# A change to a kernel

A Trainium2 kernel in Tile. Each change is traced through the code before it is run; then its result is given, and at the end why.

## The inputs

From the reference program:

~~~python
D_MODEL = 2048
BATCH = 1
SEQ = 256
DEPTH = 1
N_MEM = 256
NORM_EPS = 1e-6
SSD_WIDTH = D_MODEL // 2
SSD_HEAD_DIM = 64
SSD_HEADS = SSD_WIDTH // SSD_HEAD_DIM
SSD_GROUPS = 2
SSD_HEADS_PER_GROUP = SSD_HEADS // SSD_GROUPS
SSD_STATE = 128
SSD_CONV = 4
SSD_CHUNK = 128
SSD_CONV_DIM = SSD_WIDTH + 2 * SSD_GROUPS * SSD_STATE
SSD_IN = SSD_WIDTH + SSD_CONV_DIM + SSD_HEADS
RWKV_WIDTH = D_MODEL - SSD_WIDTH
RWKV_HEAD_DIM = 64
RWKV_HEADS = RWKV_WIDTH // RWKV_HEAD_DIM
RWKV_DECAY_RANK = 96
RWKV_AAA_RANK = 96
RWKV_GATE_RANK = 256
RWKV_IN = 3 * RWKV_WIDTH + RWKV_DECAY_RANK + RWKV_AAA_RANK + RWKV_GATE_RANK
RWKV_LN_EPS = 64e-5
MIX_WIDTH = SSD_WIDTH + RWKV_WIDTH
D_IN = SSD_IN + RWKV_IN
XATTN_HEADS = 4
XATTN_HEAD_DIM = D_MODEL // XATTN_HEADS
D_FF = 4 * D_MODEL
N_Q_HEADS = 16
N_KV_HEADS = 2
HEAD_DIM = 64
Q_PER_KV = N_Q_HEADS // N_KV_HEADS
WINDOW = 128
BLOCK = 128
ATTN_WIDTH = N_Q_HEADS * HEAD_DIM
KV_WIDTH = N_KV_HEADS * HEAD_DIM
SSM_GROUP = 16
def setup_inputs(seed=0):
    out = dict(first_inputs(seed))
    for name, value in second_inputs(seed + 1).items():
        if name != "x":
            out[name + "_2"] = value
    return out
def setup_inputs(seed=0):
    import zlib
    import numpy as np
    out = dict(_drawn_inputs(seed))
    spreads = {}
    factors = {'ssd_conv_b': 5.883,
     'ssd_norm_g': 4.377,
     'rwkv_w2': 6.392,
     'rwkv_a0': 3.647,
     'rwkv_k_k': 4.021,
     'rwkv_k_a': 2.707,
     'rwkv_ln_w': 7.649,
     'rwkv_ln_b': 8.0,
     'norm_x_g': 8.0,
     'norm_mem_g': 8.0,
     'norm_ffn_g': 2.973,
     'attn_norm_g_2': 6.805,
     'b_in_2': 4.392,
     'attn_sinks_2': 17.051,
     'ssm_a_re_2': 64.0,
     'ssm_a_im_2': 30.192,
     'ssm_log_dt_2': 37.48,
     'ssm_b_re_2': 41.376,
     'ssm_b_im_2': 46.216,
     'ssm_c_re_2': 42.456,
     'ssm_c_im_2': 42.584,
     'b_glu_2': 8.0,
     'ffn_norm_g_2': 3.642,
     'conv_b_2': 5.382,
     'final_norm_g_2': 7.755}
    for name, (base, spread) in spreads.items():
        noise = np.random.default_rng([zlib.crc32(name.encode()), seed]).standard_normal(out[name].shape)
        drawn = base * np.exp(spread * noise) if base else spread * noise
        out[name] = __import__('jax').numpy.asarray(drawn.astype(out[name].dtype))
    for name, factor in factors.items():
        out[name] = (out[name] * factor).astype(out[name].dtype)
    return out
~~~

## The kernel

This version passes the check below. Parts that the changes do not touch are left out, as marked.

~~~python
import math
from contextlib import ExitStack
import numpy as np
import concourse.bass as bass
import concourse.tile as tile
from concourse import mybir
from concourse._compat import with_exitstack
F32 = mybir.dt.float32
F32R = mybir.dt.float32r
I32 = mybir.dt.int32
AF = mybir.ActivationFunctionType
ALU = mybir.AluOpType
AX = mybir.AxisListType
P = 128
S = 256
D = 2048
EPS = 1e-6
K0 = math.exp(-0.5)
RAW, AHEAD = 3, 4
NG, NM, NX = 42, 35, 6
NT, T2, NTM, KB = 6, 6, 8, 3
NMM, NMB, NMC = 4, 5, 7
WIDE = {"w_in": 8, "wk": 8, "w1": 16, "w2a": 4, "w2b": 4, "w2c": 2, "w_out2": 4, "w_up": 22, "w_da": 4, "w_db": 4}
LIVE, OL, LAT, XS = 4, 4, 0.28, 1.0
VM, VT, XM = 2, 1, 8
_rw = [(n, i) for i in range(8) for n in "krv"]
_sd = [("bc", i) for i in range(4)] + [("xs", i) for i in range(8)] + [("z", i) for i in range(8)]
IN_TILES = [("pw", 0), ("pa", 0), ("pg", 0), ("pg", 1)]
for _r, _s in zip(range(0, 24, 4), (None, 0, 4, 8, 12, 16)):
    IN_TILES += _rw[_r:_r + 4] + ([] if _s is None else _sd[_s:_s + 4])
def _blocks(widths, k):
    out, off = [], 0
    nk = k // P
    for w in widths:
        units, kc = [], 1024 // w
        for c in range(0, nk, kc):
            n = min(kc, nk - c)
            units.append((c, n, off))
            off += P * n * w
        out.append((w, units))
    return out, off
def _flat(w, widths):
    k = w.shape[0]
    nk = k // P
    parts, col = [], 0
    for width in widths:
        blk, kc = w[:, col:col + width].reshape(nk, P, width), 1024 // width
        for c in range(0, nk, kc):
            parts.append(np.ascontiguousarray(blk[c:c + kc].transpose(1, 0, 2)).reshape(-1))
        col += width
    return np.concatenate(parts)
CUT_D = [512] * 3 + [256, 128, 128]
CUT_IN = [512] + [256] * 20 + [512]
CUT_K = [256] * 8
CUT_O = [256] * 8
SEQ = [("w_in", range(len(CUT_IN))), ("wk", range(len(CUT_K))), ("wv", range(4)), ("w_outa", range(len(CUT_O))), ("w_outb", range(len(CUT_O))), ("wq", range(4)), ("wo", range(4)),
       ("w1", range(6)), ("w2a", range(4)), ("w1", range(6, 11)), ("w2b", range(4)),
       ("w1", range(11, 16)), ("w2c", range(len(CUT_D))), ("w_in2", range(12)), ("w_ba", range(4)),
       ("w_glu", range(2)), ("w_bs", range(4)), ("w_out2", range(4)), ("w_up", range(11)), ("w_da", range(4)),
       ("w_up", range(11, 22)), ("w_db", range(len(CUT_D)))]
WIDTHS = {
    "w_in": CUT_IN,
    "wk": CUT_K, "wv": [512] * 4, "w_outa": CUT_O, "w_outb": CUT_O, "wq": [512] * 4, "wo": [512] * 4,
    "w1": [512] * 16, "w2a": [512] * 4, "w2b": [512] * 4, "w2c": CUT_D,
    "w_in2": [512] * 11 + [256],
    "w_glu": [512] * 2, "w_ba": [512] * 4, "w_bs": [512] * 4, "w_out2": [512] * 4,
    "w_up": [512] * 22, "w_da": [512] * 4, "w_db": CUT_D,
}
KDIM = {
    "w_in": D, "wk": D, "wv": D, "w_outa": 1024, "w_outb": 1024, "wq": D, "wo": D, "w1": D, "w2a": 3072, "w2b": 2560, "w2c": 2560,
    "w_in2": D, "w_glu": 512, "w_ba": 1024, "w_bs": 512, "w_out2": D, "w_up": D, "w_da": 2816, "w_db": 2816,
}
VECS = [
    ("norm_mix_g", 16), ("norm_mem_g", 16), ("norm_x_g", 16), ("norm_ffn_g", 16), ("final_norm_g", 16),
    ("attn_norm_g_2", 16), ("ffn_norm_g_2", 16), ("final_norm_g_2", 16),
    ("mu_pw", 1), ("mu_pa", 1), ("mu_pg", 2), ("mu_r", 8), ("mu_k", 8), ("mu_v", 8),
    ("w0", 8), ("a0", 8), ("k_k", 8), ("k_a", 8), ("r_k", 8), ("ln_w", 8), ("ln_b", 8),
    ("conv_w", 48), ("conv_b", 12), ("ssd_d", 8), ("ssd_norm_g", 8),
    ("b_q", 8), ("b_k", 1), ("b_v", 1), ("b_u", 4), ("b_ga", 16), ("b_gs", 16),
    ("a_re", 16), ("a_im", 16), ("log_dt", 16), ("ssm_d", 4), ("b_glu", 8),
    ("conv2_w", 132), ("conv2_b", 44),
    ("dt_bias", 16), ("a_log", 16), ("sinks", 16),
]
VOFF, _o = {}, 0
for _n, _c in VECS:
    VOFF[_n] = _o
    _o += _c
NVEC = _o
def _cols(v):
    v = np.asarray(v).reshape(-1)
    n = -(-v.size // P) * P
    if n != v.size:
        v = np.concatenate([v, np.zeros(n - v.size, v.dtype)])
    return v.reshape(-1, P).T
def _consts():
    i = np.arange(P)
    cc = {}
    cc["ident"] = np.eye(P)
    le = (i[:, None] <= i[None, :]).astype(np.float32)
    lt = (i[:, None] < i[None, :]).astype(np.float32)
    cc["mk"] = np.concatenate([le, lt], 1)
    bo = np.kron(np.eye(2), np.ones((64, 64)))
    cc["bones"] = bo
    cc["bone2"] = np.kron(np.eye(2), np.ones((64, 1)))
    s = np.arange(2 * P)
    dist = i[:, None] + P - s[None, :]
    cc["dist"] = np.where((dist >= 0) & (dist < P), dist, 1e33)
    slopes = (2.0 ** (-8.0 * np.arange(1, 17, dtype=np.float32) / 16)).astype(np.float32)
    cc["nslope"] = np.tile(-slopes[None, :], (P, 1))
    return {k: np.ascontiguousarray(v, dtype=np.float32) for k, v in cc.items()}
CONSTS = _consts()
COFF, _o = {}, 0
for _n, _v in CONSTS.items():
    COFF[_n] = _o
    _o += _v.shape[1]
NCONST = _o
def host(inputs):
    a = {k: np.asarray(v) for k, v in inputs.items()}
    sq = {k: (v[0] if v.ndim > 1 and v.shape[0] == 1 else v) for k, v in a.items()}
    out = {}
    def tok(x):
        return np.ascontiguousarray(x.T.reshape(16, P, S).transpose(1, 0, 2)).reshape(P, 16 * S)
    out["x"] = tok(sq["x"])
    out["mem"] = tok(sq["mem"])
    w = sq["w_in"]
    z = lambda n: np.zeros((D, n), w.dtype)
    rb = 2576
    tile_of = lambda o, i: w[:, o + i * P:o + (i + 1) * P]
    src = {"pg": rb + 3264, "r": rb, "k": rb + 1024, "v": rb + 2048, "bc": 2048, "xs": 1024, "z": 0}
    cols = [np.concatenate([w[:, rb + 3072:rb + 3168], w[:, 2560:2576], z(16)], 1),
            np.concatenate([w[:, rb + 3168:rb + 3264], z(32)], 1)]
    cols += [tile_of(src[n], i) for n, i in IN_TILES[2:]]
    out["w_in"] = _flat(np.concatenate(cols, 1), WIDTHS["w_in"])
    for n, src in (("wk", "xattn_wk"), ("wv", "xattn_wv"), ("wq", "xattn_wq"), ("wo", "xattn_wo"), ("w1", "ffn_w1"),
                   ("w_out2", "w_out_2"), ("w_bs", "w_branch_ssm_2")):
        out[n] = _flat(sq[src], WIDTHS[n])
    out["w_outa"] = _flat(sq["w_out"][:1024], WIDTHS["w_outa"])
    out["w_outb"] = _flat(sq["w_out"][1024:], WIDTHS["w_outb"])
    out["w2a"] = _flat(sq["ffn_w2"][:3072], WIDTHS["w2a"])
    out["w2b"] = _flat(sq["ffn_w2"][3072:5632], WIDTHS["w2b"])
    out["w2c"] = _flat(sq["ffn_w2"][5632:], WIDTHS["w2c"])
    hperm = np.concatenate([np.concatenate([np.arange(h * 64, h * 64 + 64), np.arange((h + 8) * 64, (h + 8) * 64 + 64)])
                            for h in range(8)])
    w = sq["w_in_2"]
    b = sq["b_in_2"]
    out["w_in2"] = _flat(np.concatenate([w[:, 1024:1792], w[:, hperm], w[:, 1792:]], 1), WIDTHS["w_in2"])
    g = sq["w_glu_2"]
    bg = sq["b_glu_2"]
    gl, bgl = [], []
    for i in range(4):
        for o in (0, 512):
            gl.append(g[:, o + i * P:o + (i + 1) * P])
            bgl.append(bg[o + i * P:o + (i + 1) * P])
    out["w_glu"] = _flat(np.concatenate(gl, 1), WIDTHS["w_glu"])
    out["w_ba"] = _flat(sq["w_branch_attn_2"][hperm], WIDTHS["w_ba"])
    w = sq["w_up_2"]
    cols = []
    for i in range(22):
        cols += [w[:, 5632 + 256 * i:5632 + 256 * (i + 1)], w[:, 256 * i:256 * (i + 1)]]
    out["w_up"] = _flat(np.concatenate(cols, 1), WIDTHS["w_up"])
    out["w_da"] = _flat(sq["w_down_2"][:2816], WIDTHS["w_da"])
    out["w_db"] = _flat(sq["w_down_2"][2816:], WIDTHS["w_db"])
    mu = sq["rwkv_mu"]
    rep = lambda v: np.tile(np.asarray(v).reshape(1, -1), (P, 1))
    cw = sq["ssd_conv_w"].reshape(4, 1536)
    cb = sq["ssd_conv_b"]
    xperm = np.concatenate([np.arange(1024, 1536), np.arange(0, 1024)])
    vec = {n: _cols(sq[n]) for n in ("norm_mix_g", "norm_mem_g", "norm_x_g", "norm_ffn_g", "final_norm_g", "attn_norm_g_2",
                                     "ffn_norm_g_2", "final_norm_g_2", "ssd_norm_g")}
    vec.update(
        mu_pw=_cols(mu[3072:3168]), mu_pa=_cols(mu[3168:3264]), mu_pg=_cols(mu[3264:3520]),
        mu_r=_cols(mu[:1024]), mu_k=_cols(mu[1024:2048]), mu_v=_cols(mu[2048:3072]),
        conv_w=np.concatenate([_cols(cw[j][xperm]) for j in range(4)], 1), conv_b=_cols(cb[xperm]),
        ssd_d=_cols(np.repeat(sq["ssd_d"], 64)),
        b_q=_cols(b[:1024][hperm]), b_k=_cols(b[1024:1152]), b_v=_cols(b[1152:1280]), b_u=_cols(b[1280:1792]),
        b_ga=_cols(b[1792:3840]), b_gs=_cols(b[3840:5888]),
        a_re=_cols(sq["ssm_a_re_2"]), a_im=_cols(sq["ssm_a_im_2"]), log_dt=_cols(np.repeat(sq["ssm_log_dt_2"], 64)),
        ssm_d=_cols(sq["ssm_d_2"]), b_glu=_cols(np.concatenate(bgl)),
        conv2_w=np.concatenate([_cols(sq["conv_w_2"][j]) for j in range(3)], 1), conv2_b=_cols(sq["conv_b_2"]),
        dt_bias=rep(sq["ssd_dt_bias"]), a_log=rep(sq["ssd_a_log"]), sinks=rep(sq["attn_sinks_2"]),
    )
    for n in ("w0", "a0", "k_k", "k_a", "r_k", "ln_w", "ln_b"):
        vec[n] = _cols(sq["rwkv_" + n])
    out["vec"] = np.ascontiguousarray(np.concatenate([vec[n] for n, _ in VECS], 1))
    out["cst"] = np.concatenate(list(CONSTS.values()), 1)
    lora = np.stack([np.pad(sq["rwkv_w2"], ((0, 32), (0, 0))), np.pad(sq["rwkv_a2"], ((0, 32), (0, 0))),
                     sq["rwkv_g2"][:P], sq["rwkv_g2"][P:]], 1)
    out["lora"] = np.ascontiguousarray(lora.reshape(P, 4, 8, P).transpose(2, 0, 1, 3)).reshape(8, P, 4 * P)
    lane = np.arange(P)[:, None, None] % 32 // 8
    c, i = np.arange(8)[None, :, None], np.arange(32)[None, None, :]
    out["eye32"] = np.ascontiguousarray((i == 4 * c + lane).astype(np.float32)).reshape(P, 256)
    bl = np.zeros((2, P, 4, P), np.float32)
    cl = np.zeros((2, P, 16, 32), np.float32)
    for r, (bn, cn) in enumerate((("ssm_b_re_2", "ssm_c_re_2"), ("ssm_b_im_2", "ssm_c_im_2"))):
        bb, cc = sq[bn], sq[cn]
        for gg in range(32):
            i, e = gg // 2, gg % 2
            bl[r, 32 * (i % 4) + 16 * e:32 * (i % 4) + 16 * e + 16, i // 4, 64 * e:64 * e + 64] = bb[gg].T
            cl[r, 64 * e:64 * e + 64, i, 16 * e:16 * e + 16] = cc[gg].T
    out["s5b"] = np.ascontiguousarray(bl.transpose(1, 0, 2, 3)).reshape(P, -1)
    out["s5c"] = np.ascontiguousarray(cl.transpose(1, 0, 2, 3)).reshape(P, -1)
    return out
class Meter:
    FIXED = {"pe": 0.03, "dve": 0.07, "act": 0.09, "pool": 0.27}
    RATE = {"pe": 0.00167, "dve": 0.00105, "act": 0.00085, "pool": 0.00193}
    def __init__(self):
        self.clk = dict.fromkeys(self.FIXED, 0.0)
        self.t = 0.0
    def now(self):
        return self.clk["pe"]
    def charge(self, kind, n, dtype=F32):
        cost = self.FIXED[kind] + self.RATE[kind] * n if dtype == F32 else 0.000419 * n
        start = max(self.clk[kind], self.now())
        self.clk[kind] = start + cost
        self.t = max(self.t, start) + cost + LAT
class Metered:
    def __init__(self, meter, kind, eng):
        self.meter, self.kind, self.eng = meter, kind, eng
    def __getattr__(self, name):
        f = getattr(self.eng, name)
        if name == "dma_start":
            return f
        def call(o, *a, **k):
            self.meter.charge(self.kind, math.prod(o.shape[1:]), a[0].dtype if name == "matmul" else F32)
            return f(o, *a, **k)
        return call
class Engines:
    def __init__(self, nc, meter):
        self.sync = nc.sync
        self.vector, self.scalar = Metered(meter, "dve", nc.vector), Metered(meter, "act", nc.scalar)
        self.gpsimd, self.tensor = Metered(meter, "pool", nc.gpsimd), Metered(meter, "pe", nc.tensor)
class Late:
    def __init__(self, items, start):
        self.items, self.start = items, start
    def __getitem__(self, k):
        return self.items[self.start + k]
class Rows(dict):
    def __init__(self, net):
        super().__init__()
        self.net = net
    def __missing__(self, name):
        while name not in self:
            assert self.net.sides
            self.net.step(True)
        return self[name]
class Net:
    def __init__(self, ctx, tc, io):
        self.meter = Meter()
        self.tc, self.nc, self.io, self.ctx = tc, Engines(tc.nc, self.meter), io, ctx
        pool = lambda name, bufs, **k: ctx.enter_context(tc.tile_pool(name=name, bufs=bufs, **k))
# ... lines 251 to 257 left out
        self.mp = self.mctx.enter_context(tc.tile_pool(name="m", bufs=NM, side="right"))
        self.tp = pool("tmp", NT)
        self.sp = pool("small", 8)
        self.banks(NMM, "a")
        self.ready, self.raws, self.nraw, self.nunit = [], {}, 0, 0
        self.units, self.dmas = [], []
# ... lines 264 to 272 left out
    def banks(self, n, phase):
        if phase != "a":
            self.bankctx.close()
        self.bankctx = self.ctx.enter_context(ExitStack())
        pool = lambda name, bufs: self.bankctx.enter_context(self.tc.tile_pool(name=name + phase, bufs=bufs, space=bass.MemoryType.PSUM))
        if n < 7:
            self.ps, self.ps2, self.mmp = pool("ps", 6 - n), pool("pd", 1), pool("mm", n)
        else:
            self.ps, self.mmp = pool("ps", 8 - n), pool("mm", n)
    def g(self, name, dt=F32, shape=(P, S)):
        return self.gp.tile(list(shape), dt, tag="g", name=name)
    def m(self, name):
        return self.mp.tile([P, S], F32, tag="g", name=name)
    def tm(self, name):
        return self.tp.tile([P, S], F32, tag="tm", name=name, bufs=NTM)
    def t(self, name, dt=F32, shape=(P, S)):
        return self.tp.tile(list(shape), dt, tag="t", name=name)
    def t2(self, name):
        return self.t2p.tile([P, 512], F32, tag="t2", name=name)
    def pair(self, pl, name, dt=F32):
        return pl.tile([P, 2, S], dt, tag="p", name=name)
    def small(self, name, n, kind="s"):
        return self.sp.tile([P, n], F32, tag=f"{kind}{n}", name=name)
    def pst(self, name):
        return self.ps.tile([P, 512], F32, tag="ps", name=name)
    def pst2(self, name):
        t = self.ps2.tile([P, 2, 512], F32, tag="pd", name=name)
        return [t[:, 0], t[:, 1]]
    def tt(self, o, a, b, op, e=None):
        return (e or self.nc.vector).tensor_tensor(o, a, b, op=op)
    def mul(self, o, a, b, e=None):
        return self.tt(o, a, b, ALU.mult, e)
    def add(self, o, a, b, e=None):
        return self.tt(o, a, b, ALU.add, e)
    def sub(self, o, a, b, e=None):
        return self.tt(o, a, b, ALU.subtract, e)
    def stt(self, o, a, s, b, op0, op1):
        return self.nc.vector.scalar_tensor_tensor(o, a, s, b, op0=op0, op1=op1)
    def ts(self, o, a, s1, s2, op0, op1=ALU.bypass, e=None):
        return (e or self.nc.vector).tensor_scalar(o, a, s1, s2, op0=op0, op1=op1)
    def act(self, o, a, f, **k):
        return self.nc.scalar.activation(o, a, f, **k)
    def split(self, src, name, scale=None, pools=None):
        if pools is None or isinstance(pools, tuple):
            hi, lo = ((pl or self.gp).tile([P, S], F32R, tag="g", name=name + e) for e, pl in zip("hl", pools or (None, None)))
            out = hi, lo
        else:
            out = self.pair(pools, name, F32R)
            hi, lo = out[:, 0], out[:, 1]
        if scale is None:
            self.act(hi, src, AF.Copy)
            self.sub(lo, src, hi.bitcast(F32))
        else:
            self.act(hi, src, AF.Copy, scale=scale)
            self.stt(lo, src, scale, hi.bitcast(F32), ALU.mult, ALU.subtract)
        return out
    def beside(self, mms):
        for n, (o, a, b, first, last) in enumerate(mms):
            ins = self.nc.tensor.matmul(o, a, b, start=first, stop=last)
            if n:
                self.tc.keep_in_program_order(ins)
    def side(self, gen, hop=0.0):
        self.sides.append([self.meter.t, gen, hop])
    def step(self, force=False):
        mt, keep = self.meter, self.meter.t
        if force and self.sides:
            mt.clk["pe"] = min([e[0] for e in self.sides if e[0] > mt.now()], default=mt.now())
        for e in list(self.sides):
            if e[0] <= mt.now():
                mt.t = max(e[0], mt.now())
                try:
                    next(e[1])
                    e[0] = mt.t + e[2]
                except StopIteration:
                    self.sides.remove(e)
        mt.t = keep
    def limited(self, kind, n, gen):
        while self.busy.get(kind, 0) >= n:
            yield
        self.busy[kind] = self.busy.get(kind, 0) + 1
        yield from gen
        self.busy[kind] -= 1
    def drain(self):
        while self.sides:
            self.step(True)
    def fetch(self, upto, between=None):
        while self.nraw < min(upto, len(self.units)):
            dn, db, dw, dc, dm, off = self.units[self.nraw]
            raw = self.rawp.tile([P, 1024], F32, tag="raw", name=f"raw_{dn}_{db}_{dc}")
            src = self.io[dn][off:off + P * dm * dw].rearrange("(p f) -> p f", p=P)
            for a, b in self.pieces(self.nraw, dm, dw):
                self.nc.sync.dma_start(raw[:, a:b], src[:, a:b])
                if between:
                    between.pop()()
            self.raws[self.nraw] = raw
            self.nraw += 1
    def pieces(self, unit, m, width):
        return [(k * width, (k + 1) * width) for k in range(m)] if unit == 0 else [(0, m * width)]
    def prep(self, between=None):
        if self.nunit == len(self.units):
            return
        name, b, width, c0, m, _ = self.units[self.nunit]
        self.fetch(self.nunit + RAW)
        self.meter.t = self.meter.now()
        raw = self.raws.pop(self.nunit)[:, :m * width]
        wh = self.whp.tile([P, 1024], F32R, tag="wh", name=f"wh_{name}_{b}_{c0}")[:, :m * width]
        wl = self.wlp.tile([P, 1024], F32R, tag="wl", name=f"wl_{name}_{b}_{c0}")[:, :m * width]
        for a, e in self.pieces(self.nunit, m, width):
            self.nc.scalar.copy(wh[:, a:e], raw[:, a:e])
            self.sub(wl[:, a:e], raw[:, a:e], wh[:, a:e].bitcast(F32))
            if between:
                between.pop()()
        self.nunit += 1
        v = lambda x: x.rearrange("p (k n) -> p k n", k=m)
        self.ready.append((name, b, c0, m, v(wh), v(wl), self.meter.t))
    def gemm(self, name, acts, evac, blocks=None, moving_w=False, hook=None):
        nc, mt = self.nc, self.meter
        widths = WIDTHS[name]
        nk = KDIM[name] // P
        cnt = 0
        for blk in (range(len(widths)) if blocks is None else blocks):
            width = widths[blk]
            wide = blk < WIDE.get(name, 0)
            base = sum(widths[:blk]) // P
            nt = 2 if moving_w else width // P
            pss = [self.mmp.tile([P, 512], F32, tag="mm", name=f"mm_{name}_{blk}_{i}") for i in range(nt)]
            for c in range(0, nk, 1024 // width):
                rn, rb, c0, m, wh, wl, t = self.ready.pop(0)
                mt.clk["pe"] = max(mt.now(), t)
                assert (rn, rb, c0) == (name, blk, c)
                for n in range(nt):
                    s = slice(n * P, (n + 1) * P)
                    for k in range(m):
                        while acts[c + k] is None:
                            self.step(True)
                        pair = not isinstance(acts[c + k], tuple)
                        hi, lo = (acts[c + k][:, 0], acts[c + k][:, 1]) if pair else acts[c + k]
                        first, last = c + k == 0, c + k == nk - 1
                        if moving_w:
                            o = pss[n]
                            ops = ((o, hi[:, s], wl[:, k]), (o, lo[:, s], wh[:, k]), (o, hi[:, s], wh[:, k]))
                        else:
                            o = pss[n][:, :S]
                            if pair and wide:
                                both = acts[c + k].rearrange("p a n -> p (a n)")
                                ops = ((pss[n], wh[:, k, s], both), (o, wl[:, k, s], hi))
                                if last:
                                    ops = ops[::-1]
                            else:
                                ops = ((o, wh[:, k, s], hi), (o, wh[:, k, s], lo), (o, wl[:, k, s], hi))
                        for q, (o, a, b) in enumerate(ops):
                            nc.tensor.matmul(o, a, b, start=first and q == 0, stop=last and q == len(ops) - 1)
                    mt.t = mt.now()
                    if c0 + m == nk:
                        if moving_w:
                            evac(blk, n, pss[n])
                        else:
                            o = pss[n][:, :S]
                            if wide:
                                f = self.tm(f"fold{name}{base + n}")
                                self.act(f, pss[n][:, S:], AF.Copy)
                                self.add(f, f, o)
                                o = f
                            evac(base + n, o)
                    self.step()
                if hook:
                    hook(cnt)
                self.prep()
                cnt += 1
    def rsqrt_small(self, v, n, name, kind="s", e=None):
        nc = self.nc
        t = self.small(name + "t", n, kind)
        y = self.small(name + "y", n, kind)
        nc.vector.tensor_single_scalar(t.bitcast(I32), v.bitcast(I32), 1, op=ALU.arith_shift_right)
        self.ts(y.bitcast(I32), t.bitcast(I32), -1.0, float(0x5F3759DF), ALU.mult, ALU.add)
        self.ts(v, v, -0.5, None, ALU.mult, e=e)
        for _ in range(3):
            self.mul(t, y, y, e)
            self.mul(t, t, v, e)
            if e is None:
                self.stt(y, t, 1.5, y, ALU.add, ALU.mult)
            else:
                self.ts(t, t, 1.5, None, ALU.add, e=e)
                self.mul(y, y, t, e)
        return y
    def col_sums(self, acc, name, pt=None):
        pt = self.pst(name) if pt is None else pt
        accs = acc if isinstance(acc, list) else [acc]
        for c in range(2):
            for k, a in enumerate(accs):
                self.nc.tensor.matmul(pt[:, c:c + 1], a[:, c * P:(c + 1) * P], self.ones, start=k == 0, stop=k == len(accs) - 1)
        return pt
    def bcast(self, col, name, pt=None):
        pt = self.pst(name) if pt is None else pt
        for c in range(2):
            self.nc.tensor.matmul(pt[:, c * P:(c + 1) * P], col[:, c:c + 1].broadcast_to((P, P)), self.ident,
                                  start=True, stop=True)
        return pt[:, :S]
    def rms_col(self, acc, n, eps, name, pt=None, e=None):
        kind = "s" if pt is None else "n"
        pt = self.col_sums(acc, name + "ss") if pt is None else self.col_sums(acc, name, pt)
        v = self.small(name + "v", 2, kind)
        self.ts(v, pt[:, 0:2], 1.0 / n, eps, ALU.mult, ALU.add)
        return self.rsqrt_small(v, 2, name, kind, e)
    def norm_rows(self, acc, n, eps, name, wait=1):
        for _ in range(wait):
            yield
        pt = self.pst(name + "ss") if name == "in" else self.mmp.tile([P, 512], F32, tag="mm", name=name + "ss")
        self.C[name] = self.rms_col(acc, n, eps, name, pt)
        if wait:
            yield
        self.R[name] = self.row(self.C[name], "row_" + name, pt[:, S:])
        yield
    def row(self, col, name, pt=None):
        r = self.rowp.tile([P, S], F32, tag="row", name=name)
        self.act(r, self.bcast(col, name + "b", pt), AF.Copy)
        return r
    def v(self, name, i=0, n=1):
        o = VOFF[name] + i
        return self.vec[:, o:o + n]
    def c(self, name, a=0, b=None):
        o = COFF[name]
        return self.cst[:, o + a:o + (CONSTS[name].shape[1] if b is None else b)]
    def shift_mix(self, ut, mu, i, out, rows=P):
        self.act(out, ut[:rows, 4:260], AF.Copy, scale=self.half["1-" + mu][:rows, i:i + 1])
        self.stt(out, ut[:rows, 3:259], self.v(mu, i)[:rows], out, ALU.mult, ALU.add)
    def utile(self, ps, rB, name):
        ut = self.up.tile([P, 260], F32, tag="u", name=name)
        self.nc.gpsimd.memset(ut[:, 0:4], 0.0)
        self.mul(ut[:, 4:260], ps, rB)
        return ut
    def rwkv_prep(self, i, ur, uk, uv, qd):
        nc = self.nc
        st = qd[i] = {}
        r, k, v = (self.m(f"{n}{i}") for n in "rkv")
        self.shift_mix(uk, "mu_k", i, k)
        self.shift_mix(ur, "mu_r", i, r)
        self.shift_mix(uv, "mu_v", i, v)
        yield
        while i > self.outs + LIVE:
            yield
        lo = self.g(f"lora{i}")
        nc.sync.dma_start(lo, self.io["lora"][i][:, 0:S])
        lws = self.split(lo, f"lora{i}")
        yield
        pt = self.pst(f"wa{i}")
        for a, x in enumerate((self.th, self.pa)):
            self.hilo(pt[:, a * S:(a + 1) * S], [w[:96, a * P:(a + 1) * P] for w in lws], x)
        sg, ic = self.t(f"sg{i}"), self.t(f"ic{i}")
        self.act(sg, pt[:, :S], AF.Tanh, scale=0.5, bias=self.half["w0"][:, i:i + 1])
        self.act(ic, pt[:, S:], AF.Tanh, scale=0.5, bias=self.half["a0"][:, i:i + 1])
        cs = self.csp.tile([P, 2, 129], F32, tag="cs", name=f"cs{i}")
        e1 = self.csp.tile([P, 2, 129], F32, tag="cs", name=f"e1{i}")
        nc.gpsimd.memset(cs[:, :, 0:1], 0.0)
        for c in range(2):
            nc.vector.tensor_tensor_scan(cs[:, c, 1:], self.onesf, sg[:, c * P:(c + 1) * P], 0.0, op0=ALU.add, op1=ALU.add)
        yield
        bm = self.small(f"bm{i}", 4)
        self.ts(bm[:, 0:2], cs[:, :, 64], K0 / 2, None, ALU.mult)
        self.ts(bm[:, 2:4], cs[:, :, 64], -K0 / 2, None, ALU.mult)
        sc = self.scp.tile([P, 1], F32, tag="sc", name=f"sc{i}")
        self.sub(sc, cs[:, 0, 64:65], cs[:, 0, 128:129])
        self.sub(sc, sc, cs[:, 1, 64:65])
        e2 = self.t(f"e2{i}")
        for c in range(2):
            self.act(e1[:, c], cs[:, c], AF.Exp, scale=-K0 / 2, bias=bm[:, c:c + 1])
            self.act(e2[:, c * P:(c + 1) * P], cs[:, c, 1:], AF.Exp, scale=K0 / 2, bias=bm[:, 2 + c:3 + c])
        self.act(sc, sc, AF.Exp, scale=K0 / 2)
        kq = self.t(f"kq{i}")
        self.act(kq, k, AF.Square, scale=self.v("k_k", i))
        ka, be, al, rh = (self.g(f"{n}{i}") for n in ("ka", "be", "al", "rh"))
        w = lambda a: a.rearrange("p (c t) -> p c t", c=2)
        self.stt(w(al), w(k), self.v("k_k", i), e1[:, :, :P], ALU.mult, ALU.mult)
        self.stt(be, ic, 1.0, e2, ALU.add, ALU.mult)
        self.stt(be, k, self.v("k_k", i), be, ALU.mult, ALU.mult)
        k2 = self.t(f"k2{i}")
        self.ts(k2, ic, -1.0, self.half["k_a"][:, i:i + 1], ALU.add, ALU.mult)
        self.stt(k2, k2, 1.0, k, ALU.add, ALU.mult)
        yield
        pt = self.pst(f"ss{i}")
        for c in range(2):
            nc.tensor.matmul(pt[:, 2 * c:2 * c + 2], kq[:, c * P:(c + 1) * P], self.c("bone2"), start=True, stop=True)
        nn = self.nnp.tile([P, 4], F32, tag="nn", name=f"nn{i}")
        self.ts(nn, pt[:, 0:4], 1e-24, -2.0, ALU.max, ALU.mult)
        nc.vector.reciprocal(nn, nn)
        self.mul(ka, k2, e2)
        self.mul(w(rh), w(r), e1[:, :, 1:])
        q = self.t(f"q{i}")
        self.stt(q, r, self.v("r_k", i), k2, ALU.mult, ALU.mult)
        qh, ql = self.halves(self.t(f"qh{i}", F32R), self.t(f"ql{i}", F32R), q)
        yield
        pb = self.pst(f"pb{i}")
        nc.tensor.matmul(pb[:, :S], self.bones, qh, start=True, stop=False)
        nc.tensor.matmul(pb[:, :S], self.bones, ql, start=False, stop=True)
        bon = self.g(f"bon{i}")
        self.mul(bon, pb[:, :S], v)
        vt = self.g(f"vt{i}")
        for c in range(2):
            nc.tensor.transpose(pb[:, S + c * P:S + (c + 1) * P], v[:, c * P:(c + 1) * P], self.ident)
        self.act(vt, pb[:, S:], AF.Copy)
        yield
        ga = [self.g(f"ga{i}{h}") for h in range(2)]
        pts = self.pst2(f"gb{i}")
        rows = [slice(64 * h, 64 * h + 64) for h in range(2)]
        ch = [slice(c * P, (c + 1) * P) for c in range(2)]
        self.beside([(pts[h][:, cc], be[rows[h], cc], al[rows[h], cc], True, True) for cc in ch for h in range(2)])
        for h in range(2):
            for c, cc in enumerate(ch):
                self.stt(ga[h][:, cc], pts[h][:, cc], nn[:, 2 * c + h:2 * c + h + 1], self.c("mk", P), ALU.mult, ALU.mult)
        st.update(ka=ka, be=be, al=al, rh=rh, vt=vt, ga=ga, bon=bon, sc=sc, nn=nn)
        yield
    def rwkv_inv(self, qn, qd):
        nc = self.nc
        gp = nc.gpsimd
        iv = lambda n: self.ivp.tile([P, 1024], F32, tag="iv", name=f"{n}{qn}")
        Dt = iv("D")
        d4 = Dt.rearrange("p (c g h) -> p c g h", g=4, h=8)
        for i in (2 * qn, 2 * qn + 1):
            for h in range(2):
                for q in range(4):
                    s = slice(32 * q, 32 * q + 32)
                    o = (i % 2) * 4 + 2 * h
                    src = qd[i]["ga"][h].rearrange("p (c t) -> p t c", c=2)[s, 32 * q:32 * q + 32]
                    gp.tensor_copy(d4[s, :, 0, o:o + 2], src)
        gp.tensor_copy(d4[:, :, 1:], d4[:, :, 0:1].broadcast_to((P, 32, 3, 8)))
        for _ in range(3):
            yield
        L = iv("L")
        nc.vector.transpose(L, Dt)
        small = lambda n: self.ivp.tile([P, 256], F32, tag="ivt" + n, name=f"{n}{qn}", bufs=1)
        T, W = small("T"), small("W")
        nc.sync.dma_start(W, self.io["eye32"])
        w3 = W.rearrange("p (c i) -> p c i", i=32)
        for k in range(31, 0, -1):
            c0 = k // 4
            n = 8 - c0
            t3 = T[:, :n * k].rearrange("p (c i) -> p c i", i=k)
            self.mul(t3, L[:, 32 * k:32 * k + k].unsqueeze(1).broadcast_to((P, n, k)),
                     w3[:, c0:, k:k + 1].broadcast_to((P, n, k)), gp)
            self.add(w3[:, c0:, :k], w3[:, c0:, :k], t3, gp)
        for _ in range(4):
            yield
        Q, M = iv("Q"), iv("M")
        j3 = lambda a, n: a.rearrange("p (j c) -> p j c", c=n)
        m3 = j3(M, P)
        Md, MdT, Wc, Y1, Z64 = Q[:, :256], Q[:, 256:512], Q[:, 512:768], T, Q[:, 512:]
        d, z64 = j3(Md, 32), j3(Z64, 64)
        self.tc.keep_in_program_order(nc.vector.transpose(Wc, W))
        nc.vector.tensor_copy(d, Wc.rearrange("p (t o) -> p o t", o=8))
        nc.vector.transpose(MdT, Md)
        gp.memset(M, 0.0)
        gp.memset(Q[:64, 512:], 0.0)
        yield
        blk = [slice(32 * q, 32 * q + 32) for q in range(4)]
        lo, hi = slice(0, 64), slice(64, P)
        gs = [qd[i]["ga"][h][:, c * P:(c + 1) * P] for i in (2 * qn, 2 * qn + 1) for h in range(2) for c in range(2)]
        c32 = [slice(32 * j, 32 * j + 32) for j in range(8)]
        c64 = [slice(64 * j, 64 * j + 64) for j in range(8)]
        pts = self.pst2(f"ia{qn}")
        self.beside([(pts[q // 2][blk[q + 1], c32[j]], gs[j][blk[q], blk[q + 1]], MdT[blk[q], c32[j]], True, True)
                     for j in range(8) for q in (0, 2)])
        self.act(Y1[blk[1]], pts[0][blk[1], :256], AF.Copy)
        nc.vector.tensor_copy(Y1[blk[3]], pts[1][blk[3], :256])
        for q in range(4):
            self.act(m3[blk[q], :, blk[q]], d[blk[q]], AF.Copy)
        for q in range(2):
            gp.tensor_copy(z64[blk[q], :, blk[q]], j3(MdT, 32)[blk[q]])
        yield
        pts = self.pst2(f"ib{qn}")
        self.beside([(pts[q // 2][blk[q], c32[j]], Y1[blk[q + 1], c32[j]], Md[blk[q + 1], c32[j]], True, True)
                     for j in range(8) for q in (0, 2)])
        self.beside([(pts[0][blk[1], c32[j]], Md[blk[1], c32[j]], Y1[blk[1], c32[j]], True, True) for j in range(8)])
        self.act(z64[blk[1], :, blk[0]], j3(pts[0][blk[1], :256], 32), AF.Copy)
        nc.vector.tensor_copy(m3[blk[0], :, blk[1]], j3(pts[0][blk[0], :256], 32))
        nc.vector.tensor_copy(m3[blk[2], :, blk[3]], j3(pts[1][blk[2], :256], 32))
        yield
        pt = self.pst(f"ic{qn}")
        self.beside([(pt[hi, c64[j]], gs[j][lo, hi], Z64[lo, c64[j]], True, True) for j in range(8)])
        self.act(Z64[hi], pt[hi], AF.Copy)
        yield
        pt = self.pst(f"id{qn}")
        self.beside([(pt[lo, c64[j]], Z64[hi, c64[j]], m3[hi, j, hi], True, True) for j in range(8)])
        nc.vector.tensor_copy(m3[lo, :, hi], j3(pt[lo], 64))
        qd["inv"] = m3
    def rwkv_out(self, i, qd):
        nc = self.nc
        st = qd[i]
        ka, be, al, rh, vt, nn, inv = (st["ka"], st["be"], st["al"], st["rh"], st["vt"], st["nn"], qd["inv"])
        hq = (i % 2) * 4
        yt = ka
        h64 = lambda h: slice(64 * h, 64 * h + 64)
        pt = self.pst(f"kt{i}")
        nc.tensor.transpose(pt[:, :P], ka[:, :P], self.ident)
        nc.tensor.transpose(pt[:, P:S], be[:, :P], self.ident)
        kbt = self.gp.tile([P, S], F32, tag="kb", name=f"kbt{i}", bufs=KB)
        self.act(kbt[:, :P], pt[:, :P], AF.Copy)
        self.mul(kbt[:, P:].rearrange("p (h j) -> p h j", h=2), pt[:, P:S].rearrange("p (h j) -> p h j", h=2),
                 nn[:, 0:2].unsqueeze(2).broadcast_to((P, 2, 64)))
        s0 = None
        for c in range(2):
            cc = slice(c * P, (c + 1) * P)
            gks = []
            pts = self.pst2(f"gkp{i}{c}")
# ... lines 676 to 731 left out
        pt = self.pst(f"yT{i}")
# ... lines 733 to 744 left out
    def ssd_conv(self, j, ps, rB):
        ut = self.utile(ps, rB, f"uc{j}")
        w = lambda tap: self.half["conv_w"][:, tap * 12 + j:tap * 12 + j + 1]
        y = self.tm(f"cv{j}")
        self.act(y, ut[:, 4:260], AF.Identity, scale=w(3), bias=self.half["conv_b"][:, j:j + 1])
        for tap in (2, 1, 0):
            self.stt(y, ut[:, 1 + tap:257 + tap], w(tap), y, ALU.mult, ALU.add)
        o = self.m(f"xbc{j}")
        self.silu2(o, y)
        return o
    def silu2(self, o, y):
        self.act(o, y, AF.Tanh)
        self.stt(o, o, 1.0, y, ALU.add, ALU.mult)
    def ssd(self, u0):
        nc = self.nc
        s1 = self.ssdp
        sm = lambda n, k=32: s1.tile([P, k], F32, tag=n, name="ssd_" + n)
        pt = self.pst("dtT")
# ... lines 763 to 784 left out
        pt = self.pst("cs")
# ... lines 786 to 792 left out
        pt = self.pst("csT")
        for c in range(2):
            nc.tensor.transpose(pt[:16, c * P:(c + 1) * P], pcs[:, 16 * c:16 * c + 16], self.ident)
        csh, csl, one = (s1.tile([P, k], F32R, tag=n, name="ssd_" + n) for n, k in (("csh", S), ("csl", S), ("one", 16)))
# ... lines 797 to 804 left out
        pt = self.pst("cb")
# ... lines 806 to 809 left out
        cb = s1.tile([P, 4, P], F32, tag="cb", name="cbm")
        self.mul(cb, pt.rearrange("p (a b) -> p a b", a=4), tri.unsqueeze(1).broadcast_to((P, 4, P)))
        yield
        pt = self.pst("bt")
# ... lines 814 to 889 left out
    def sq_acc(self, acc, src, first, scale=None, e=None):
        kw = {} if scale is None else {"scale": scale}
        sq = acc if first else self.tm("sq")
        self.act(sq, src, AF.Square, **kw)
        if not first:
            self.add(acc, acc, sq, e)
    def hilo(self, o, a, b, first=True, last=True):
        (ah, al), (bh, bl) = a, b
        for q, (x, y) in enumerate(((ah, bh), (ah, bl), (al, bh))):
            self.nc.tensor.matmul(o, x, y, start=first and q == 0, stop=last and q == 2)
    def halves(self, hi, lo, src):
        self.act(hi, src, AF.Copy)
        self.sub(lo, src, hi.bitcast(F32))
        return hi, lo
    def xattn(self, h):
# ... lines 905 to 908 left out
        pt = self.pst(f"sc{h}")
# ... lines 910 to 923 left out
        pt = self.pst(f"pT{h}")
# ... lines 925 to 927 left out
        ph, pl = self.halves(*(self.t2p.tile([P, 2, S], F32R, tag="t2", name=f"pT{h}{e}") for e in "hl"),
                             pt.rearrange("p (a m) -> p a m", a=2))
        vs = [[self.halves(*(self.tp.tile([P, S], F32R, tag="tm", name=f"vs{h}{mt}{a}{e}", bufs=NTM) for e in "hl"), self.vtok[h][mt][a])
# ... lines 931 to 989 left out
        pt = self.pst(f"wo{i}")
# ... lines 991 to 995 left out
    def cell(self, name, dt=F32):
        if self.ncell % 16 == 0:
            self.cells = self.g(f"cells{self.ncell // 16}")
        o = 16 * (self.ncell % 16)
        self.ncell += 1
        c = self.cells[:, o:o + 16]
        return c if dt == F32 else c.bitcast(dt)
    def exp_exact(self, x):
        T = self.cell
# ... lines 1005 to 1024 left out
    def s5_setup(self):
        nc = self.nc
        T = self.cell
        are, aim, ldt = self.v("a_re", 0, 16), self.v("a_im", 0, 16), self.v("log_dt", 0, 16)
# ... lines 1029 to 1088 left out
        self.s5mag = self.s5p.tile([P, 16], F32, tag="mag", name="mag")
# ... lines 1090 to 1093 left out
        self.czr = self.s5p.tile([P, 16, 32], F32, tag="czr", name="czr")
        self.czi = self.s5p.tile([P, 16, 32], F32, tag="czi", name="czi")
# ... lines 1096 to 1109 left out
        for b in range(2):
            c = self.s5p.tile([P, 16, 16], F32, tag=f"ct{b}", name=f"ct{b}")
            s = self.s5p.tile([P, 16, 16], F32, tag=f"st{b}", name=f"st{b}")
# ... lines 1113 to 1140 left out
        tmp = lambda n: self.tm(f"{n}{i}")
# ... lines 1142 to 1204 left out
def tile_net(ctx, tc, io, out):
    m = Net(ctx, tc, io)
    nc = m.nc
    pool = lambda name, bufs: ctx.enter_context(tc.tile_pool(name=name, bufs=bufs))
    m.rowp = pool("row", 2)
    m.t2p = pool("t2", T2)
    m.vec = m.cp.tile([P, NVEC], F32, tag="vec", name="vec")
    m.cst = m.cp.tile([P, NCONST], F32, tag="cst", name="cst")
    m.ident = m.c("ident")
    m.ones = m.cp.tile([P, 1], F32, tag="ones", name="ones")
    m.onesf = m.cp.tile([P, P], F32, tag="onesf", name="onesf")
    nc.gpsimd.memset(m.ones, 1.0)
    nc.gpsimd.memset(m.onesf, 1.0)
    R, C = m.R, m.C
    mixctx = ExitStack()
    mpool = lambda name, bufs: mixctx.enter_context(tc.tile_pool(name=name, bufs=bufs))
# ... lines 1221 to 1227 left out
        def __init__(self, src, gain, name, early):
            self.src, self.gain, self.name, self.early = src, gain, name, early
            self.acts, self.acc, self.raw = [None] * 16, m.m("acc" + name), {}
        def load(self, k):
            if k < 16:
                self.raw[k] = xt = (m.m if self.early else m.tm)(f"{self.name}{k}")
                nc.sync.dma_start(xt, io[self.src][:, k * S:(k + 1) * S])
        def split(self, k):
            if k < 16:
                xt = self.raw.pop(k)
                self.acts[k] = m.split(xt, f"{self.name}s{k}", scale=self.gain[:, k:k + 1], pools=m.ap)
                if self.early:
                    self.raw[k] = xt
                else:
                    self.square(k, xt)
        def square(self, k, xt):
            m.sq_acc(self.acc, xt, k == 0)
            if k == 15:
                m.side(m.norm_rows(self.acc, D, EPS, self.name, 0))
    gmix = m.cp.tile([P, 16], F32, tag="gmix", name="gmix")
# ... lines 1248 to 1251 left out
    warm = m.cp.tile([P, 1], F32, tag="warm", name="warm")
# ... lines 1253 to 1271 left out
    def halves():
        for n, w in (("w0", 8), ("a0", 8), ("k_a", 8), ("conv_w", 48), ("conv_b", 12)):
            m.half[n] = t = m.cp.tile([P, w], F32, tag="half_" + n, name="half_" + n)
            m.ts(t, m.v(n, 0, w), 0.5, None, ALU.mult, e=nc.gpsimd)
        for n, w in (("mu_pw", 1), ("mu_pa", 1), ("mu_pg", 2), ("mu_r", 8), ("mu_k", 8), ("mu_v", 8)):
            m.half["1-" + n] = t = m.cp.tile([P, w], F32, tag="1-" + n, name="om_" + n)
            m.ts(t, m.v(n, 0, w), -1.0, 1.0, ALU.mult, ALU.add, e=nc.gpsimd)
    def hook_in(cnt):
        nonlocal ms
        if cnt == 2:
            nc.sync.dma_start(m.cst, io["cst"])
            m.bones = m.cp.tile([P, P], F32R, tag="bones", name="bonesr")
# ... lines 1284 to 1306 left out
    def quarter(q, qd):
        while len([1 for i in (2 * q, 2 * q + 1) if "bon" in qd.get(i, {})]) < 2:
            yield
        while m.outs < 2 * (q - 1):
            yield
        yield from m.limited("inv", 1, m.rwkv_inv(q, qd))
        for i in (2 * q, 2 * q + 1):
            m.side(m.limited("out", OL, m.rwkv_out(i, qd)))
    def evac_in(n, ps):
        rB = R["in"]
        kind, i = IN_TILES[n]
        if kind == "pw":
# ... lines 1319 to 1322 left out
            m.th = m.halves(*(m.mp.tile([P, S], F32R, tag="g", name="th" + e)[:96] for e in "hl"), d[:96])
            m.side(m.ssd(u0), XS)
        elif kind == "pa":
# ... lines 1326 to 1328 left out
            m.pa = m.halves(*(m.mp.tile([P, S], F32R, tag="g", name="pa" + e)[:96] for e in "hl"), d[:96])
# ... lines 1330 to 1355 left out
    def evac_k(n, ps):
        m.kT[n] = m.m(f"kT{n}")
        m.mul(m.kT[n], ps, R["mem"])
    m.gemm("wk", ms.acts, evac_k)
    m.vtok = [[None, None] for _ in range(4)]
    def evac_v(blk, mt, ps):
        tl = []
        for a in range(2):
            o = (m.m if blk < VM else m.tm if blk == VT else m.g)(f"v{blk}{mt}{a}")
            m.ts(o, ps[:, a * S:(a + 1) * S], C["mem"][:, mt:mt + 1], None, ALU.mult)
            tl.append(o)
        m.vtok[blk][mt] = tl
    mix, xin, freed = [None] * 16, [None] * 16, 0
    def hook_wv(cnt):
        nonlocal freed
        if cnt >= 24:
            freed = cnt - 23
    def mix_split():
        for k in range(16):
            while m.mix[k] is None or freed < 1 + k // 2:
                yield
            mix[k] = m.split(m.mix[k], f"mix{k}", pools=m.ap)
            if k % 2:
                yield
# ... lines 1380 to 1383 left out
    def hook_oa(cnt):
        for n in range(2 * cnt, min(2 * cnt + 2, 16)):
            xin[n] = (m.m if n < XM else m.g)(f"xin{n}")
            ins = nc.sync.dma_start(xin[n], io["x"][:, n * S:(n + 1) * S])
            late(ins)
    def evac_oa(n, ps):
        m.add(xin[n], xin[n], ps)
    m.gemm("w_outa", mix, evac_oa, hook=hook_oa)
    x = None
    def open_x():
        nonlocal x
        m.drain()
        mixctx.close()
        x = pool("x", 1).tile([P, 16, S], F32, tag="x", name="xres")
    def after(n, gvec, accs, name, nxt):
        nxt[n] = m.split(x[:, n], f"{name}{n}", scale=gvec, pools={"xu": m.ap, "xa": (None, m.mp if n < 8 else None)}.get(name, m.mp))
        for acc, sc in accs:
            m.sq_acc(acc, x[:, n], n == 0, sc)
    xa, acc1 = [None] * 16, m.g("acc1")
    def evac_o1(n, ps):
        if n == 0:
            open_x()
        m.add(x[:, n], xin[n], ps)
        xin[n] = None
        after(n, m.v("norm_x_g", n), [(acc1, None)], "xa", xa)
    m.gemm("w_outb", Late(mix, 8), evac_o1)
    mix = m.mix = None
    m.banks(NMB, "b")
    m.meter.FIXED, m.meter.RATE = dict(m.meter.FIXED, pool=0.1), dict(m.meter.RATE, pool=0.0018)
    m.side(m.norm_rows(acc1, D, EPS, "x"))
    m.qT, m.oT = [None] * 16, [None] * 16
    def evac_q(n, ps):
        t = m.t(f"qT{n}")
        m.mul(t, ps, R["x"])
        m.qT[n] = m.split(t, f"qs{n}")
        if n % 4 == 3:
            m.side(m.xattn(n // 4))
# ... lines 1421 to 1423 left out
    def evac_wo(n, ps):
        if n == 0:
            m.qT = m.kT = m.vtok = None
            m.mctx.close()
            m.mp = ctx.enter_context(tc.tile_pool(name="mb", bufs=16, side="right"))
        m.add(x[:, n], x[:, n], ps)
        after(n, m.v("norm_ffn_g", n), [(acc2, None)], "xf", xf)
    m.gemm("wo", m.oT, evac_wo)
    m.oT = None
    def ffn_norm():
        yield from m.norm_rows(acc2, D, EPS, "ffn")
        rr = m.rowp.tile([P, S], F32, tag="row", name="row2sq")
        m.mul(rr, R["ffn"], R["ffn"])
        R["ffn2"] = rr
        yield
        yield from m.s5_setup()
    s5ctx = ExitStack()
    m.s5p = s5ctx.enter_context(tc.tile_pool(name="s5p", bufs=1))
    m.s5b = [m.s5p.tile([P, 2, 4, P], F32R, tag=f"s5b{e}", name=f"s5b{e}") for e in "hl"]
    for a in range(2):
        raw = m.t2(f"s5braw{a}")
# ... lines 1445 to 1449 left out
    fa = m.sp.tile([P, 16], F32, tag="fa", name="fa", bufs=1)
# ... lines 1451 to 1455 left out
        def evac_1(n, ps):
            z, t = m.t(f"z{n}"), m.t(f"zz{n}")
            m.act(z, ps, AF.Relu)
            m.stt(t, ps, 0.0, z, ALU.max, ALU.mult)
            hid[n - 4 * b0] = m.split(t, f"hid{n}", pools=m.ap if n - 4 * b0 < 16 else None)
        def evac_2(n, ps):
            t = m.t(f"f{n}")
            m.mul(t, ps, R["ffn2"])
            m.add(x[:, n], x[:, n], t)
            if end:
                after(n, fa[:, n:n + 1], [(acc3, None), (acc4, m.v("final_norm_g", n))], "xb", xb)
# ... lines 1467 to 1473 left out
        pt = m.pst("r34ss")
# ... lines 1475 to 1485 left out
    bq8 = m.sp.tile([P, 8], F32, tag="bq8", name="bq8", bufs=1)
    late(m.ts(bq8, m.v("b_q", 0, 8), 0.125, None, ALU.mult))
    bgh = m.sp.tile([P, 32], F32, tag="bgh", name="bgh", bufs=1)
    late(m.ts(bgh, m.v("b_ga", 0, 32), 0.5, None, ALU.mult))
    bglh = m.sp.tile([P, 8], F32, tag="bglh", name="bglh", bufs=1)
# ... lines 1491 to 1511 left out
            def vtr():
                yield
                pt = m.pst("v2")
                for c in range(2):
                    nc.tensor.transpose(pt[:, c * P:(c + 1) * P], vb[:, c * P:(c + 1) * P], m.ident)
                m.v2 = m.g("v2t")
                m.act(m.v2, pt[:, :S], AF.Copy)
# ... lines 1519 to 1529 left out
    xb = None
    ss = [None] * 4
    pend = {}
    def evac_glu(n, ps):
        if n % 2 == 0:
            pend[0] = t = m.t(f"gv{n}")
            m.ts(t, ps, m.v("b_glu", n), None, ALU.add)
        else:
            t = m.t(f"gg{n}")
            m.act(t, ps, AF.Tanh, scale=0.5, bias=bglh[:, n:n + 1])
            m.stt(t, t, 1.0, pend[0], ALU.add, ALU.mult)
            ss[n // 2] = m.split(t, f"ss{n}", scale=0.5)
    def evac_ba(n, ps):
        m.stt(sg[n], sg[n], 1.0, ps, ALU.add, ALU.mult)
    mg = [None] * 16
    def evac_bs(n, ps):
        m.stt(sg[16 + n], sg[16 + n], 1.0, ps, ALU.add, ALU.mult)
        m.add(sg[n], sg[n], sg[16 + n])
        mg[n] = m.split(sg[n], f"mg{n}", scale=0.5, pools=m.mp)
# ... lines 1549 to 1553 left out
    m.hx = pool("hx", NX)
    m.banks(NMC, "c")
    m.gemm("w_bs", ss, evac_bs)
    sg = ss = None
    xu, acc5 = [None] * 16, m.g("acc5")
    def evac_o2(n, ps):
        late(m.stt(x[:, n], x[:, n], m.v("final_norm_g", n), R["r3"], ALU.mult, ALU.mult))
        m.add(x[:, n], x[:, n], ps)
        after(n, m.v("ffn_norm_g_2", n), [(acc5, None)], "xu", xu)
# ... lines 1563 to 1587 left out
        def evac_d(n, ps):
            m.add(x[:, n], x[:, n], ps)
            if half:
                if n < 15:
                    m.sq_acc(acc6, x[:, n], n == 0)
                else:
                    m.act(sq6, x[:, n], AF.Square)
                m.act(x[:, n], x[:, n], AF.Copy, scale=m.v("final_norm_g_2", n))
# ... lines 1596 to 1604 left out
def kernel(**inputs):
# ... lines 1606 to 1609 left out
    for name, a in host(inputs).items():
        arrays[f"in_{name}_dram"] = a
        io[name] = nc.dram_tensor(f"in_{name}_dram", a.shape, mybir.dt.from_np(a.dtype), kind="ExternalInput").ap()
    out = nc.dram_tensor("out_0_dram", (P, 16 * S), F32, kind="ExternalOutput").ap()
# ... lines 1614 to 1619 left out
~~~

## The check

Each version is built for the chip and then run in the instruction-level simulator with its race detector on. The run must end, and the outputs must be finite and agree with the reference within bounds. A version can fail by a data race, a semaphore race, a deadlock, NaN or inf, wrong values, a read of memory that it has not written, or a refusal by the build. The simulator fills memory that was never written with NaN and refuses most reads of bytes that still belong to an earlier tile. Tile gives a tile its slot at its first write; tiles of one tag take their slots in the order in which the code first writes them, while other ready work may be reordered; a deadlock over slots is found when the kernel is built. The race detector takes semaphore waits and drains, with what follows from them, as order. Queue order serves between TensorE's matmuls and transposes, except in the row-tile case below; on another engine it does not order a compute instruction's write after an earlier compute instruction's read, whatever the distance. It also counts as data races, when nothing orders them, two engines on one PSUM bank and 32-partition quadrant, reads included; two matmuls from different row tiles of one tiling mode into one bank and quadrant; and two Pool instructions in which different Q7 cores both read or both write the same 16 partitions, the cores being counted from each operand's start partition. A wait on an engine's compute instruction covers its earlier compute instructions. Most reads of SBUF or PSUM bytes last written under another tensor's name are refused, padding included.

## Change 1, to the kernel above

~~~diff
--- before.py
+++ after.py
@@ -19,7 +19,7 @@
 RAW, AHEAD = 3, 4
 NG, NM, NX = 42, 35, 6
 NT, T2, NTM, KB = 6, 6, 8, 3
-NMM, NMB, NMC = 4, 5, 7
+NMM, NMB, NMC = 4, 4, 7
 WIDE = {"w_in": 8, "wk": 8, "w1": 16, "w2a": 4, "w2b": 4, "w2c": 2, "w_out2": 4, "w_up": 22, "w_da": 4, "w_db": 4}
 LIVE, OL, LAT, XS = 4, 4, 0.28, 1.0
 VM, VT, XM = 2, 1, 8
~~~

### Trace

1. The diff has one hunk. `NMB` goes from 5 to 4. Its one printed use is `m.banks(NMB, "b")`, which sizes the phase-b PSUM pools `psb` (tag `ps`), `pdb` (tag `pd`) and `mmb` (tag `mm`). No SBUF pool, shape, index, instruction or operand changes.

2. PSUM space. `banks` runs `pool("ps", 6 - n), pool("pd", 1), pool("mm", n)` for `n < 7`.
 - Before: `ps` 1 slot, `pd` one `[P, 2, 512]` fp32 tile of 2 banks, `mm` 5 slots, so 1 + 2 + 5 = 8 banks.
 - After: 2 + 2 + 4 = 8 banks. Each `[P, 512]` fp32 tile is 2048 bytes per partition, one bank.
 - The Trainium skill, "PSUM — Partial Sum Buffer", gives 8 banks per partition, so the total fits exactly. These are also the sizes of phase a, with `NMM = 4`.

3. Users of `mm` in phase b. By `SEQ`, the phase runs from `wq` to `w_glu`; `m.banks(NMC, "c")` comes just before `w_bs`. Each block allocates `pss = [... for i in range(nt)]` with `nt = width // P`.
 - The 512-wide blocks give `nt = 4`.
 - `CUT_D` for `w2c` gives 4, 4, 4, 2, 1, 1, and the last block of `w_in2` gives 2.
 - The maximum is 4, equal to the new slot count, so the spare slot is gone. The other printed user is `norm_rows`, with `self.mmp.tile([P, 512], F32, tag="mm", name=name + "ss")`.

4. Can one block's four tiles wait on the next block's? For `wq`, `nk = 16` and `1024 // 512 = 2`, so `c` runs 0, 2, ..., 14.
 - At `c = 0` all four tiles take their first write, for n = 0..3.
 - At `c = 14`, `c0 + m == nk` holds and each tile is evacuated after its own last matmul.
 - Block 1's tile 0 is first written after all four evacuations are traced, and those read only block 0's tiles and `R["x"]`. No cycle forms between blocks, provided the row exists; the next steps test that.

5. Does the norm tile become a fifth live `mm` tile? `m.side(m.norm_rows(acc1, D, EPS, "x"))` uses `wait=1`, and `side` stores `e[0] = self.meter.t`.
 - `step` advances a side only `if e[0] <= mt.now()`, and `gemm` calls `self.step()` after each `n`.
 - The first `next` only yields. The second allocates `xss` and writes it through `col_sums`. The third runs `row`, whose `act` copy out of `pt[:, S:]` is the last read.
 - So `xss` is opened at one step and finished at the next step at which the side is due.

6. When do those steps fall? Before `side` is called, the last `evac_o1` charged `add`, `act`, `stt`, `act` and `add`.
 - Each charge is `FIXED + RATE * 256 + LAT`: about 0.62 on dve and 0.59 on act. Together `mt.t` leads the PE clock by about 3.0 or more.
 - `xa` holds `F32R` tuples, so each `n` of `wq` issues 2 × 3 matmuls at `0.000419 * 256 = 0.107`, which is 0.64 per `n`.
 - The first unit spans 4 × 0.64 = 2.6, under 3.0. The line `mt.clk["pe"] = max(mt.now(), t)` can move the clock only at a unit's start.
 - If the side is already due at the step after n = 0, its first `next` yields there. The second, after n = 1, writes `xss` as the third tile.
 - `rms_col` then charges about 13 small dve operations at 0.35 each, about 4.6. The side's `row` step therefore falls well after n = 3.

7. Both timings lead to a cycle.
 - Late case: `mm_wq_0_0..3` hold all four slots when `xss` needs its first write. A slot frees only after `evac_q`'s `m.mul(t, ps, R["x"])` reads a tile, and `R["x"]` is written by `row` from `xss`. So `xss` waits for a release, the release waits for `R["x"]`, and `R["x"]` waits for `xss`.
 - Early case: `xss` takes slot three and `mm_wq_0_2` takes slot four. `mm_wq_0_3` needs `xss` released, which depends only on `acc1` and the row chain. Tile may reorder ready work, so this case can resolve.
 - Step 7's opening claim is therefore too strong: only the late case is a certain cycle.

8. Which case holds? Step 6 puts the side's due time about 3.0 or more past the PE clock at the end of `w_outb`.
 - The early case needs the first `wq` unit's ready time `t` to lift the clock by nearly that much.
 - If that unit was prepared `AHEAD` units earlier, such a jump is unlikely.
 - Even a first `next` after n = 2 puts `xss` after n = 3, as the fifth tile. The late case is the one the numbers give.
 - The `m.gemm("wq", ...)` call and the initial `prep` calls are in lines left out.

9. Remaining places.
 - `ffn_norm` opens `ffnss` in `mm` during `w1`. `evac_1` does not read `R["ffn"]`, so those tiles free without the row.
 - `norm34` takes `m.pst("r34ss")` from `ps`, which gains a slot.
 - A second `ps` slot adds no race, because two live tiles never share a bank.

10. Weighing. Space fits and no access is added. The fifth `mm` slot served `xss` while four `wq` accumulators stayed open. With four slots the wait in step 7 closes on itself at the first block of phase b. A slot deadlock is found when the kernel is built, before any simulated fault. The forecast is a deadlock.

Verdict before the run: it deadlocks (chance of passing: 6 in 100).

### Result

The version deadlocked.

~~~text
DeadlockException: Deadlock detected!
Tile xss_8892 (needed by I-8893, InstMatmult from kernel.py::225) is waiting for a slot of tag 'mm' of pool 'mmb' (bufs=4); all of that tag's slots are held by mm_wq_0_0_8840, mm_wq_0_1_8841, mm_wq_0_2_8842, mm_wq_0_3_8843.
Tile vs100h_9777 (needed by I-9779, InstActivation from kernel.py::225) is waiting for a slot of tag 'tm' of pool 'tmp' (bufs=8); all of that tag's slots are held by vs000h_9397, vs000l_9398, vs001h_9401, vs001l_9402, vs010h_9405, vs010l_9406, vs011h_9409, vs011l_9410.
Tile wh_wq_1_8_9203 (needed by I-9205, InstTensorCopy from kernel.py::225) is waiting for a slot of tag 'wh' of pool 'wh' (bufs=4); all of that tag's slots are held by wh_wq_1_0_9043, wh_wq_1_2_9073, wh_wq_1_4_9127, wh_wq_1_6_9173.
Tile raw_wq_1_14_9268 (needed by I-9269, InstDMACopy from kernel.py::364) is waiting for a slot of tag 'raw' of pool 'raw' (bufs=3); all of that tag's slots are held by raw_wq_1_10_9171, raw_wq_1_12_9201, raw_wq_1_8_9125.
If the tiles on a line above must be live at the same time, raise bufs= for their tag or give some of them another tag.
  line 1614, in kernel: with tile.TileContext(nc, schedule_with_timeline_sim=True) as tc:
~~~

## Trying a fix

Step 7's late case is the fault: `xss_8892` waits while `mm_wq_0_0_8840` to `mm_wq_0_3_8843` hold all four `mm` slots. A repair must open `xss` outside `mmb`; `psb` has two slots, and the printed `xattn` tiles follow `qT`.

~~~diff
--- before.py
+++ after.py
@@ -478,5 +478,5 @@
         for _ in range(wait):
             yield
-        pt = self.pst(name + "ss") if name == "in" else self.mmp.tile([P, 512], F32, tag="mm", name=name + "ss")
+        pt = self.pst(name + "ss") if name in ("in", "x") else self.mmp.tile([P, 512], F32, tag="mm", name=name + "ss")
         self.C[name] = self.rms_col(acc, n, eps, name, pt)
         if wait:
~~~

`xss` now opens in `ps`, so `R["x"]` no longer needs a release from the `wq` accumulators and `evac_q` can free them. PSUM stays at 2 + 2 + 4 = 8 banks. `ffnss` stays in `mm`, where `evac_1` frees tiles without its row. The remaining risk is a left-out `mm` user in `xattn` or the S5 code that the first deadlock hid; the printed ones use `pst`, so a pass is likelier. Chance of passing: 80 in 100.

The patched version passed the check.

The run confirms that `xss` in `ps` removes the deadlock with `NMB = 4` kept, that `ffnss` can stay in `mm`, and that the left-out lines hid no second fault that the check finds. The patch cures the fault for the check and gives up no part of the change; `xss` only takes a turn in one of the two `ps` slots. The fix section's "must open `xss` outside `mmb`" is too strict: `xss` depends only on `acc1`, so tracing the whole of `norm_rows` before the first `wq` accumulator would also break this cycle. That repair was not run. The patched version was not run on a chip.

## Why change 1 failed

By the check's text a tile gets its slot at its first write, and by the message a tile waits while every slot of its tag is held. A tile that is first written after the holders, and whose value their evacuation reads, therefore needs a slot beyond theirs. Before the change `mmb` had five slots: four for the accumulators of a 512-wide block and one for the norm tile that yields `R["x"]`.

On a chip. The build stops while the instructions are being ordered, so no program exists and nothing reaches a chip.

The trace in hindsight. Step 7's late case decided it.

Step 7 opens "Both timings lead to a cycle": only the late case is shown to, as the step itself corrects. The early case is not run.

Step 6 credits the lead of "about 3.0" to the last `evac_o1`. `prep` runs afterwards and resets `self.meter.t = self.meter.now()`. Its 1024-wide copy starts behind the two `act` charges of that evacuation (0.62 on the act clock), and the copy and the subtract add 1.24 and 1.43: at least 0.62 + 1.24 + 1.43 ≈ 3.3, still above the first unit's 2.6.

Step 8's "prepared `AHEAD` units earlier" rested on left-out lines. The result settles the order: `xss` came after all four accumulators. Step 9's name `norm34` is not in the printed lines; only `pt = m.pst("r34ss")` is shown. Its reading of `ffn_norm` holds: the patched version leaves that tile in `mm` and passes.

To carry over. When a change lowers `bufs` of a tag so far that tiles open together can hold every slot, list every other tile of that tag. Check whether the release of the holders needs a value that such a tile produces, and whether that tile is first written after them.
